# A change to a kernel

A Trainium2 kernel in raw Bass. Each change is traced through the code before it is run; then its result is given, and at the end why.

## The inputs

From the reference program:

~~~python
D_MODEL = 1024
BATCH = 1
SEQ = 1024
DEPTH = 1
DEC_BATCH = 8
DEC_SEQ = 8
PAST_LEN = 8192
PAGE_SIZE = 128
MIX_WIDTH = D_MODEL
WIDTH_A = MIX_WIDTH // 2
WIDTH_B = MIX_WIDTH - WIDTH_A
CHUNK = 128
HEADS_A = 8
HEAD_DIM_A = WIDTH_A // HEADS_A
POOL_WINDOWS = (2, 4, 8, 16)
POOL_GROUPS = len(POOL_WINDOWS)
POOL_GROUP_DIM = WIDTH_B // POOL_GROUPS
POOL_HIST = max(POOL_WINDOWS) - 1
PROJ_WIDTH = 2 * WIDTH_A + WIDTH_B
N_MEM = 256
X_HEADS = 4
X_HEAD_DIM = D_MODEL // X_HEADS
N_EXPERT_GROUPS = 4
EXPERTS_PER_GROUP = 4
N_EXPERTS = N_EXPERT_GROUPS * EXPERTS_PER_GROUP
TOP_K_INNER = 2
D_EXPERT = D_MODEL // 4
EPS = 1e-6
kernel_name = "hymba_gmlp_pool_hmoe_step"
~~~

The reference program's inputs, by name, type and shape:

~~~text
x_prompt: float32 [1, 1024, 1024]
x_sample: float32 [8, 8, 1024]
cache_mem_k: float32 [1, 8, 256, 4, 256]
cache_mem_v: float32 [1, 8, 256, 4, 256]
state_pool: float32 [1, 8, 15, 512]
mem_prompt: float32 [1, 256, 1024]
g_mix: float32 [1, 1024]
w_in: float32 [1, 1024, 1536]
g_v: float32 [1, 512]
w_s: float32 [1, 8, 128, 128]
b_s: float32 [1, 8, 128]
w_pool: float32 [1, 4, 128, 128]
s_pool: float32 [1, 512]
w_out: float32 [1, 1024, 1024]
g_mem: float32 [1024]
g_xattn: float32 [1, 1024]
w_xq: float32 [1, 1024, 1024]
w_xk: float32 [1, 1024, 1024]
w_xv: float32 [1, 1024, 1024]
w_xo: float32 [1, 1024, 1024]
g_ffn: float32 [1, 1024]
w_group: float32 [1, 1024, 4]
b_group: float32 [1, 4]
w_router: float32 [1, 1024, 16]
b_router: float32 [1, 16]
w_gate: float32 [1, 16, 1024, 256]
w_up: float32 [1, 16, 1024, 256]
w_down: float32 [1, 16, 256, 1024]
g_final: float32 [1024]
~~~

## The kernel

This version passes the check below. Parts that the changes do not touch are left out, as marked.

~~~python
from contextlib import ExitStack
import numpy as np
import concourse.bass as bass
from concourse import mybir
F32 = mybir.dt.float32
I32 = mybir.dt.int32
BF16 = mybir.dt.bfloat16
F32R = mybir.dt.float32r
ALU = mybir.AluOpType
ACT = mybir.ActivationFunctionType
AX_X = mybir.AxisListType.X
ds = bass.ds
P = 128
D = 1024
KC = D // P
# ... lines 16 to 18 left out
NT = SEQ // P + 1
TS = NT - 1
WA = 512
HA, DHA = 8, 64
# ... lines 23 to 26 left out
MC = NM // P
XH, XD = 4, 256
DC = XD // P
EG, EE = 4, 4
NE = EG * EE
FE = 256
FC = FE // P
EPS = 1e-6
PAIRS = 2 * (SEQ + ROWS_S)
NTILE = (PAIRS + NE * (P - 1)) // P
MIN_TILES = -(-PAIRS // P)
NL2 = EG + NE
# ... lines 39 to 45 stand in the diff
NCST = 4 + NT + NTAB + NE + P + 2 * NT
WHOLE = 1.5 * 2 ** 23
KB = 1024
X_AT = 182 * KB + 768
# ... lines 50 to 87 left out
def bcast(ap, n):
    return ap.rearrange("p (a o) -> p a o", o=1).to_broadcast([ap.shape[0], ap.shape[1], n])
def bcast4(ap, n):
    return ap.rearrange("p a (b o) -> p a b o", o=1).to_broadcast([ap.shape[0], ap.shape[1], ap.shape[2], n])
def front_stage(nc, io, keep, base, x1_dram, kt_dram, vt_dram):
    sem = Sems(nc, keep["all"], "f")
    def at(n, s, kb, d=F32):
        return nc.alloc_sbuf_tensor_at("f_" + n, s, d, offset=base + int(kb * KB))
    ps, ident, nhalf, gcol = keep["ps"], keep["ident"], keep["nhalf"], keep["gcol"]
# ... lines 97 to 103 left out
    W = 160
# ... lines 105 to 114 left out
    junk, junkv = at("junk", [P, D], W + 52, BF16), at("junkv", [P, WA], W + 54, BF16)
    mixed = at("mixed", [P, WA], W + 55)
    bias = at("bias", [P, 2, HA], W + 57)
    st = at("st", [P, 24], W + 57.25)
# ... lines 119 to 126 left out
    c_ld, m_ld, wk0_ld, win_ld = sem("c_ld"), sem("m_ld", MC), sem("wk0_ld", 2), sem("win_ld", 3)
    rg_ld, x_ld, mix_ld, band_ld = sem("rg_ld", 2), sem("x_ld", 3), sem("mix_ld"), sem("band_ld")
    rhi_ok, rlo_ok, whi_ok, wlo_ok = (sem(n) for n in ("rhi_ok", "rlo_ok", "whi_ok", "wlo_ok"))
    const_ok, kv_ps, nat_ok, kT_ps, kT_ok = (sem(n) for n in ("const_ok", "kv_ps", "nat_ok", "kT_ps", "kT_ok"))
    k_st, v_st, kT_st, vT_ps, vT_ok = sem("k_st"), sem("v_st", 2), sem("kT_st"), sem("vT_ps"), sem("vT_ok")
    (sq_ok, r_ok, tr_ps, hTh_ok, hT_ok, v_ps, z_ps, u_ps, vg_ok, vsq_ok, vr_ok, v_ok, z_ok,
     u_ok, pool_ps, mix_ps, mixed_ok, poolT_ok, a_ok, y_ps, aT_ps, yh_ok, ah_ok, y_ok, aT_ok, out_ps, x1_ok) = (
        sem(n) for n in ("sq_ok", "r_ok", "tr_ps", "hTh_ok", "hT_ok", "v_ps", "z_ps",
                         "u_ps", "vg_ok", "vsq_ok", "vr_ok", "v_ok", "z_ok", "u_ok", "pool_ps", "mix_ps", "mixed_ok",
                         "poolT_ok", "a_ok", "y_ps", "aT_ps", "yh_ok", "ah_ok", "y_ok", "aT_ok", "out_ps", "x1_ok"))
    x1_st, cv_st, smp_st = sem("x1_st", 3), sem("cv_st"), sem("smp_st")
    WIN = (1, 2, 0)
    ORD = [TS] + list(range(TS))
# ... lines 140 to 143 left out
    def sp_program(sp, start_attention):
# ... lines 145 to 219 left out
    def pool_program(pool):
        pool.memset(ident[:, :], 0.0).then_inc(const_ok, 1)
        pool.memset(nhalf[:, :], -0.5).then_inc(const_ok, 1)
        pool.wait_ge(const_ok, 2)
        pool.affine_select(out=ident[:, :], in_=ident[:, :], compare_op=ALU.not_equal, fill=1.0, base=0,
                           pattern=[[-1, P]], channel_multiplier=1).then_inc(const_ok, 1)
        def rms(c, n, width, ok):
            pool.tensor_scalar(st[:, c + 1:c + 2], st[:, c:c + 1], 1.0 / width, EPS, ALU.mult, ALU.add).then_inc(ok, 1)
            pool.wait_ge(ok, 2 * n + 1)
            pool.tensor_tensor(st[:, c + 2:c + 3], st[:, c + 1:c + 2], nhalf[:, :], ALU.pow).then_inc(ok, 1)
        for m in range(MC):
            pool.wait_ge(sq_ok, m + 1)
            rms(4 * m, m, D, r_ok)
        def x_rms(s):
            pool.wait_ge(sq_ok, MC + s + 1)
            if s >= 2:
                pool.wait_ge(vg_ok, s - 1)
                pool.wait_ge(z_ok, s - 1)
                pool.wait_ge(u_ok, s - 1)
            rms(8 + 4 * (s % 2), MC + s, D, r_ok)
        x_rms(0)
        pool.wait_ge(mix_ld, 16 * 9)
        pool.affine_select(out=wsTs[:, :, :], in_=wsTs[:, :, :], compare_op=ALU.is_ge, fill=0.0, base=0,
                           pattern=[[0, HA], [1, ROWS_S]], channel_multiplier=-1).then_inc(const_ok, 1)
        pool.tensor_tensor(w_pool[:, :, :].rearrange("p g n -> p (g n)"), w_pool[:, :, :].rearrange("p g n -> p (g n)"),
                           mixed[:, :], ALU.mult).then_inc(const_ok, 1)
        pool.affine_select(out=wsT[:, :, :], in_=wsT[:, :, :], compare_op=ALU.is_ge, fill=0.0, base=0,
                           pattern=[[0, HA], [1, P]], channel_multiplier=-1).then_inc(const_ok, 1)
        for s in range(NT):
            if s + 1 < NT:
                x_rms(s + 1)
            pool.wait_ge(vsq_ok, s + 1)
            if s >= 1:
                pool.wait_ge(v_ok, s)
            rms(16, s, WA, vr_ok)
            if s == TS or s == 0:
                pool.wait_ge(v_ok, s + 1)
                dst = io["chunk_v_p"] if s else io["chunk_v_s"]
                pool.dma_start(dst, v[0:P if s else ROWS_S, :]).then_inc(cv_st, 16)
                pool.wait_ge(z_ok, s + 1)
                if s:
                    pool.dma_start(io["pool_p"], z[s % 2][P - HIST:P, :]).then_inc(smp_st, 16)
                else:
                    pool.dma_start(io["pool_s"][:, HIST - NL:HIST, :], z[0][0:ROWS_S, :]).then_inc(smp_st, 16)
    def act_program(act, start_attention):
# ... lines 265 to 293 left out
        def square(s):
            act.wait_ge(x_ld[s % 3], 16 * (s // 3 + 1))
            act.wait_ge(sq_ok, MC + s)
            if s >= 2:
                act.wait_ge(r_ok, 2 * (MC + s) - 2)
            act.activation(junk[:, :], xin[:, s % 3, :], ACT.Square,
                           accum_out=st[:, 8 + 4 * (s % 2):9 + 4 * (s % 2)]).then_inc(sq_ok, 1)
# ... lines 301 to 373 left out
    def dve_program(dve, start_attention):
# ... lines 375 to 460 left out
    def pe_program(pe, start_attention):
# ... lines 462 to 484 left out
        def turn(s):
            pe.wait_ge(x_ld[s % 3], 16 * (s // 3 + 1))
            pe.wait_ge(hT_ok, 2 * KC + s) if s else pe.wait_ge(kT_ok, MC)
            for c in range(KC):
                last = pe.transpose(ps[:, c // 4, c % 4 * P:(c % 4 + 1) * P], xin[:, s % 3, c * P:(c + 1) * P],
                                    ident[:, :])
            last.then_inc(tr_ps, 1)
# ... lines 492 to 537 left out
        def out(s):
            pe.wait_ge(aT_ok, s + 1)
            for h in range(2):
                if h == 0 and s >= 1:
                    pe.wait_ge(x1_ok, 2 * s - 1)
                if s == 0:
                    pe.wait_ge(rlo_ok, 4 * (5 + h))
                hi, lo = PLACE[4 + h][1:]
                last = split_product(pe, ps[:, 7 if h == 0 else 5, :],
                                     [((cTh[:, c, :], cTl[:, c, :]), (hi[:, c, :], lo[:, c, :])) for c in range(KC)])
                last.then_inc(out_ps, 1)
# ... lines 549 to 569 left out
        for s in range(NT + 1):
# ... lines 571 to 585 left out
            if s < NT:
# ... lines 587 to 591 left out
                if s >= 1:
                    pe.wait_ge(u_ok, s)
                project(s, 2, 2, u_ps)
            if s + 1 < NT:
                turn(s + 1)
# ... lines 597 to 603 stand in the diff
    F = keep["front"]
    sem = Sems(nc, keep["all"], "t")
    def at(n, s, kb, d=F32):
        return nc.alloc_sbuf_tensor_at("t_" + n, s, d, offset=base + int(kb * KB))
    X, ps, ident, nhalf = (keep[n] for n in ("x", "ps", "ident", "nhalf"))
# ... lines 609 to 623 left out
    VT = at("VT", [P, KC, NM], 210.75)
# ... lines 625 to 631 stand in the diff
    keep["attention_ld"] = [(q, 16 * 4) for q in kv_ld] + [(x_ld[0], 16 * 3), (x_ld[1], 16 * 4)]
    th_ps, hTh_ok, hT_ok, sq_ok, r_ok, zero_ok = (F[n] for n in ("tr_ps", "hTh_ok", "hT_ok", "sq_ok", "r_ok", "const_ok"))
    TH0, HT0 = MC + NT, 2 * KC + NT
    (hS_ok, qS_ps, qS_ok, qT_ps, qT_ok, fold_ps, fh_ok, fl_ok, ks_ps, max_ok, nb_ok, exp_ok, inv_ok,
     p_ok, tp_ps, pS_ok, pv_ps, oS_ok, oT_ps, oT_ok, outS_ps, sc_ps, pTh_ok, pT_ok, out_ps,
     x2_ok) = (sem(n) for n in (
# ... lines 638 to 677 left out
    def sp_program(sp):
        def load_x(t, which):
            sp.dma_start(X[:, t, :], x1_dram[t * P:(t + 1) * P, :]).then_inc(x_ld[which], 16)
# ... lines 681 to 690 left out
        for t in range(3, 7):
# ... lines 692 to 700 stand in the diff
        pool.memset(qT[:, :, :, :], 0.0).then_inc(zero_ok, 1)
        for n in range(NT):
            pool.wait_ge(sq_ok, TH0 + n + 1)
            pool.tensor_scalar(st[:, 4 * n + 1:4 * n + 2], st[:, 4 * n:4 * n + 1], 1.0 / D, EPS, ALU.mult,
                               ALU.add).then_inc(r_ok, 1)
            pool.wait_ge(r_ok, 2 * TH0 + 2 * n + 1)
            pool.tensor_tensor(st[:, 4 * n + 2:4 * n + 3], st[:, 4 * n + 1:4 * n + 2], nhalf[:, :],
                               ALU.pow).then_inc(r_ok, 1)
            if n == 0:
                pool.wait_ge(r_ok, 2 * TH0 + 2)
                pool.wait_ge(F["out_ps"], 2 * NT)
                for g in range(2):
                    rows = slice(g * ROWS_S, (g + 1) * ROWS_S)
# ... lines 714 to 726 stand in the diff
            act.wait_ge(fold_ps, k + 1)
            if k < KC:
                if k == 0:
                    act.wait_ge(zero_ok, 6 + 1)
                act.activation(WKh[:, k, :], wide(fold_bank(k)), ACT.Identity, scale=gxs[:, k:k + 1]).then_inc(fh_ok, 1)
            else:
                if k == KC + 4:
                    act.wait_ge(zero_ok, 6 + 4)
                act.copy(VWh[k - KC][:, :], wide(fold_bank(k))).then_inc(fh_ok, 1)
        def exps(k, bank, out, scale):
            act.wait_ge(nb_ok, k + 1)
            c = XH * (k % 3)
            for h in range(XH):
                last = act.activation(out[:, h * NM:(h + 1) * NM], wide(bank)[:, h * NM:(h + 1) * NM], ACT.Exp,
                                      bias=sm[:, 1, c + h:c + h + 1], scale=scale,
# ... lines 742 to 774 left out
        act.wait_ge(r_ok, 2 * TH0 + 4)
        exps(2, 2, E, st[:, 6:7])
        hi_hT(1)
        for t in range(TS + 1):
            if t >= 1:
                act.wait_ge(tp_ps, 2 + t)
                if t >= 2:
                    act.wait_ge(out_ps, 2 * (t - 1))
                act.copy(pTh[:, :, :], turned(4)).then_inc(pTh_ok, 1)
            if 1 <= t < TS:
                act.wait_ge(tp_ps, 2 + t)
                act.wait_ge(r_ok, 2 * TH0 + 2 * t + 4)
                exps(2 + t, 2, E, st[:, 4 * t + 6:4 * t + 7])
            if 1 <= t and t + 1 < TS:
# ... lines 789 to 801 stand in the diff
            if k < KC:
# ... lines 803 to 876 left out
        last.then_inc(x2_ok, 1)
        lo_hT(1)
        for t in range(TS + 1):
# ... lines 880 to 882 left out
            if 1 <= t < TS:
                maxima(2 + t, 2, (sc_ps, 2 * t + 2))
            if 1 <= t and t + 1 < TS:
# ... lines 886 to 905 stand in the diff
            pe.wait_ge(hT_ok, HT0)
            for c in range(KC):
                last = pe.transpose(ps[:, 0, c * ROWS_S:(c + 1) * ROWS_S], xS[0:ROWS_S, c * P:(c + 1) * P],
                                    ident[0:ROWS_S, 0:ROWS_S])
            last.then_inc(th_ps, 1)
        else:
            pe.wait_ge(hS_ok, 1)
            pe.wait_ge(wq_ld, 32)
            for c in range(KC):
                for g in range(2):
# ... lines 916 to 922 stand in the diff
                pe.wait_ge(F["x1_ok"], 2 * NT)
# ... lines 924 to 927 left out
            elif k == NF - 1:
                pe.wait_ge(hT_ok, HT0 + 1)
# ... lines 930 to 982 left out
        def turn(t):
            pe.wait_ge(x_ld[0 if t < 3 else 1 if t < 7 else 2], (48, 64, 16)[0 if t < 3 else 1 if t < 7 else 2])
            pe.wait_ge(hT_ok, HT0 + t) if t else pe.wait_ge(fl_ok, 14)
            for c in range(KC):
                last = pe.transpose(ps[:, c // 4, c % 4 * P:(c % 4 + 1) * P], X[:, t, c * P:(c + 1) * P], ident[:, :])
            last.then_inc(th_ps, 1)
        def scores(t, n):
            if n == 0:
                pe.wait_ge(hT_ok, HT0 + t + 1)
                pe.wait_ge(exp_ok, 2 + t) if t else pe.wait_ge(oT_ok, 1)
            split_product(pe, ps[:, 2 + n, :], [((hTh[t % 2][:, c, :], hTl[t % 2][:, c, :]), (WKh[:, c, n * 512:(n + 1) * 512],
                                                                               WKl[:, c, n * 512:(n + 1) * 512]))
                                                for c in range(KC)]).then_inc(sc_ps, 1)
# ... lines 996 to 1001 stand in the diff
        def out(t, n):
            pe.wait_ge(pT_ok, t + 1)
            if t:
                pe.wait_ge(x2_ok, 2 * t + n)
            elif n == 0:
                pe.wait_ge(x2_ok, 1)
            split_product(pe, ps[:, 6 + n, :], [((pTh[:, j, :], pTl[:, j, :]), (VWh[j][:, n * 512:(n + 1) * 512],
                                                                               VWl[j][:, n * 512:(n + 1) * 512]))
                                                for j in range(KC)]).then_inc(out_ps, 1)
# ... lines 1011 to 1044 left out
        last.then_inc(outS_ps, 1)
        pe.wait_ge(fl_ok, NF)
        turn(1)
        for t in range(TS):
            if t + 1 < TS:
                scores(t + 1, 0)
            turn_probs(t)
            if t + 1 < TS:
# ... lines 1053 to 1062 stand in the diff
        nonlocal top
        top -= -(-int(np.prod(shape[1:])) * 4 // 64) * 64
# ... lines 1065 to 1071 stand in the diff
    sb("tok", [P, NT])
    sb("pad", [P, 2])
# ... lines 1074 to 1080 stand in the diff
        sp.dma_start(dst, src).then_inc(keep["rc_ld"], 16)
    keep["routing_loads"] = len(consts)
def load_piece(sp, io, keep, n, p):
    at = n % RING * FC * D
    sp.dma_start(keep["raw"][p][:, at:at + FC * D], io["w_e"][n * P:(n + 1) * P, p * FC * D:(p + 1) * FC * D]).then_inc(
        keep["w_ld"][p], 16)
def routing_stage(nc, io, keep, base, h_dram, acc_dram):
    sem = Sems(nc, keep["all"], "r")
    X, ps, ident, nhalf, xs = (keep[n] for n in ("x", "ps", "ident", "nhalf", "xs"))
    WT, IDX, TAB, GATE = (keep[n] for n in ("wt", "idx", "tab", "gate"))
    A_ = keep["att"]
    K2 = 2 * NT
    NTHR = NT
# ... lines 1094 to 1101 stand in the diff
        size = int(np.prod(s[1:])) * (2 if d == BF16 else 4)
        t = nc.alloc_sbuf_tensor_at("r_" + n, s, d, offset=place[part])
# ... lines 1104 to 1114 stand in the diff
    HS = sb("c", "HS", [P, NT, EE])
    m = {n: sb("c", n, [P, NT]) for n in ("gmax", "gsum", "gp", "kg", "k1", "k2", "m1", "m2", "dm", "ex", "den", "rden")}
# ... lines 1117 to 1133 left out
    te, te2 = sb("b", "te", [P, NTAB, NE], BF16), nc.alloc_sbuf_tensor_at("r_te2", [P, NTAB, NE], F32, offset=base + 20 * KB)
    irow_b = sb("a", "irow_b", [P, P], BF16)
# ... lines 1136 to 1145 stand in the diff
    thr = cst[:, 4:4 + NTHR]
    c = 4 + NTHR
# ... lines 1148 to 1156 stand in the diff
            t = ORD[n]
            sp.wait_ge(A_["x2_ok"], 2 * n + 1)
            sp.dma_start(acc_dram[t * P:(t + 1) * P, :], X[:, t, :]).then_inc(keep["acc_st"], 16)
        for n in range(TS - 1):
            store(n)
        sp.wait_ge(A_["sc_ps"], 2 * TS)
        for n in range(RING):
            for p in (1, 2):
                if n:
                    sp.wait_ge(keep["w_ld"][p], 16 * n)
                load_piece(sp, io, keep, n, p)
        sp.wait_ge(A_["out_ps"], 2 * TS)
        for n in range(RING):
            if n:
                sp.wait_ge(keep["w_ld"][0], 16 * n)
            load_piece(sp, io, keep, n, 0)
        sp.wait_ge(xs_ok, NT)
        for n in range(TS - 1, NT):
# ... lines 1175 to 1239 stand in the diff
        act.wait_ge(A_ok, 1)
        act.activation(An[:, 1, :, :], A[:, :, :], ACT.Identity, scale=p1).then_inc(pA_ok, 1)
# ... lines 1242 to 1279 stand in the diff
        for n in range(NT):
            last = pe.matmul(ps[:, 6, (n + 1) * NE:(NT + 1) * NE].rearrange("p (t e) -> p t e", e=NE), ones_b[:, :],
                             Ms[:, n:n + 1, :].to_broadcast([P, NT - n, NE]), start=False, stop=(n == NT - 1))
        last.then_inc(cnt_ps, 1)
        pe.wait_ge(nA_ok, 1)
        pe.wait_ge(pA_ok, 1)
        for i in range(K2):
            pe.wait_ge(big_ok, i + 1)
            last = pe.matmul(ps[:, 7, 0:2 * NTILE].rearrange("p (a n) -> p a n", a=2), big_b[:, i, :], An[:, :, i, :],
                             start=(i == 0), stop=(i == K2 - 1))
        last.then_inc(idx_ps, 1)
    def pe_gates(pe):
        pe.wait_ge(G_ok, 1)
        for i in range(K2):
            last = pe.matmul(ps[:, 4, 0:3 * NTILE].rearrange("p (a n) -> p a n", a=3), big_b[:, i, :], G[:, :, i, :],
# ... lines 1295 to 1310 stand in the diff
            count[0] += 1
            ins.then_inc(step_ok, 1)
# ... lines 1313 to 1319 stand in the diff
        for i in range(2):
# ... lines 1321 to 1327 stand in the diff
            then(v(t4a[:, :, :], x, bcast(top, 4), ALU.is_equal))
            then(v(t4a[:, :, :], t4a[:, :, :], f4, ALU.mult))
# ... lines 1330 to 1332 left out
        v(d4[:, :, :], GL, bcast(m["gmax"][:, :], 4), ALU.subtract).then_inc(d_ok, 1)
# ... lines 1334 to 1405 left out
    def dve_tables(dve):
# ... lines 1407 to 1425 left out
        dve.wait_ge(gate_ps, 1)
        then(dve.tensor_copy(GATE[:, :], ps[:, 4, 0:NTILE]))
# ... lines 1428 to 1434 stand in the diff
        pe.matmul(out, xh, wl, start=False, stop=False)
        last = pe.matmul(out, xl, wh, start=False, stop=(n == len(pairs) - 1))
    return last
def experts_stage(nc, io, keep, h_dram, acc_dram):
    PIECE = FC * D
    assert 2 * PIECE == KC * 2 * FE
    sem = Sems(nc, keep["all"], "e")
    def at(n, s, kb, d=F32):
        return nc.alloc_sbuf_tensor_at("e_" + n, s, d, offset=keep["base"] + int(kb * KB))
    ps, ident, IDX, IDXR, IDXF, TAB, GATE, X, st = (
        keep[n] for n in ("ps", "ident", "idx", "idxr", "idxf", "tab", "gate", "x", "ast"))
    Wh, Wl, raw, w_ld = keep["Wh"], keep["Wl"], keep["raw"], keep["w_ld"]
    xTh, xTl = ([at(f"xT{n}{i}", [P, KC, P], 144 + 8 * i + (0 if n == "h" else 4), F32R) for i in range(2)] for n in "hl")
    xg, ring = keep["xg"], X[:, 0:4, :]
    aTh, aTl = (at(f"aT{n}", [P, FC, P], 176 if n == "h" else 177, F32R) for n in "hl")
    sg = at("sg", [P, FE], 178)
    nhalf = keep["nhalf"]
    done, gf = X[:, 4:4 + DONE, :], X[:, TS - 1, :]
    junk = at("junk", [P, D], 172, BF16)
    x_ld, a_ld, y_st, acc_st = sem("x_ld", XG), sem("a_ld"), sem("y_st"), keep["acc_st"]
# ... lines 1455 to 1461 stand in the diff
                         "y_ok"))
    turned = ps[:, 0:2, :].rearrange("p b (c t) -> p (b c) t", t=P)
# ... lines 1464 to 1469 left out
    def end(eng, e, row=3):
# ... lines 1471 to 1481 left out
    def sp_program(sp):
# ... lines 1483 to 1493 left out
    def pool_program(pool):
# ... lines 1495 to 1509 left out
        def scatter(j):
            pool.wait_ge(y_ok, 2 * j + 2)
            if j:
                pool.wait_ge(y_st, 16 * j)
# ... lines 1514 to 1521 stand in the diff
        def factors(j):
            c = 3 * (j % 2)
            pool.wait_ge(sq_ok, SQ0 + j + 1)
            pool.tensor_scalar(st[:, c + 1:c + 2], st[:, c:c + 1], 1.0 / D, EPS, ALU.mult, ALU.add).then_inc(r_ok, 1)
            pool.wait_ge(r_ok, 2 * SQ0 + 2 * j + 1)
            pool.tensor_tensor(st[:, c + 2:c + 3], st[:, c + 1:c + 2], nhalf[:, :], ALU.pow).then_inc(r_ok, 1)
        def finish(j, signal):
            pool.wait_ge(f_ok, j - EARLY + 1)
            if j > EARLY and signal is f_st:
                pool.wait_ge(f_st, 16 * (j - EARLY))
# ... lines 1532 to 1555 left out
    def act_program(act):
# ... lines 1557 to 1573 left out
        def square(j):
            act.wait_ge(y_ok, 2 * j + 2)
            act.wait_ge(sq_ok, SQ0 + j)
            if j >= EARLY + 2:
                act.wait_ge(f_ok, j - EARLY - 1)
            c = 3 * (j % 2)
            act.activation(junk[:, :], ring[:, j % 4, :], ACT.Square, accum_out=st[:, c:c + 1]).then_inc(sq_ok, 1)
# ... lines 1581 to 1600 left out
    def dve_program(dve, tables):
# ... lines 1602 to 1662 left out
    def pe_program(pe, gates):
        def turn(j, like):
            pe.wait_ge(x_ld[j % XG], 16 * (j // XG) + 16)
            if like >= 1:
                pe.wait_ge(xT_ok, j)
            for c in range(KC):
                last = pe.transpose(ps[:, c // 4, c % 4 * P:(c % 4 + 1) * P], xg[:, j % XG, c * P:(c + 1) * P],
                                    ident[:, :])
            last.then_inc(tr_ps, 1)
# ... lines 1672 to 1720 left out
def build(nc, io):
# ... lines 1722 to 1724 left out
    h_dram = nc.dram_tensor("h_rows", [NT * P, D], F32, kind="Internal").ap()
    acc_dram = nc.dram_tensor("acc_rows", [NT * P, D], F32, kind="Internal").ap()
    with ExitStack() as ctx:
        sb = lambda c, n, s, d=F32: c.enter_context(nc.sbuf_tensor(n, s, d))
        keep = {"all": ctx}
        keep["ps"] = ctx.enter_context(nc.psum_tensor("ps", [P, 8, 512], F32))
        keep["ident"] = sb(ctx, "ident", [P, P])
        keep["nhalf"] = sb(ctx, "nhalf", [P, 1])
        keep["gcol"] = sb(ctx, "gcol", [P, 4 * KC + NG])
        keep["ast"], keep["asm"], keep["gxs"] = sb(ctx, "ast", [P, 4 * NT]), sb(ctx, "asm", [P, 3, 3 * XH]), sb(ctx, "gxs", [P, KC])
        base = -(-nc.sbuf_base // 64) * 64
        x_at = base + X_AT
# ... lines 1737 to 1744 stand in the diff
        keep["idxr"] = nc.alloc_sbuf_tensor_at("idxr", [P, NTILE], I32, offset=x_at - 1216)
        keep["idxf"] = nc.alloc_sbuf_tensor_at("idxf", [P, NTILE], I32, offset=x_at - 1344)
        keep["tab"] = nc.alloc_sbuf_tensor_at("tab", [P, 5, NTAB], I32, offset=x_at - 1088)
        routing_buffers(nc, x_at - 1344, keep)
        keep["base"] = base
        for i, (n, d) in enumerate((("Wh", F32R), ("Wl", F32R), ("raw", F32))):
# ... lines 1751 to 1760 stand in the diff
        with nc.Block() as block:
            @block.sync
            def _(sp):
                front[0](sp, att[0][0])
                att[0][1](sp)
                route[0](sp)
                experts[0](sp)
# ... lines 1768 to 1775 stand in the diff
                front[2](act, att[2][0])
                att[2][1](act, route[2][0])
                route[2][1](act)
# ... lines 1779 to 1791 left out
def kernel(**inputs):
    import concourse.bacc as bacc
    from concourse.bass_utils import run_bass_kernel_spmd
    np_in = {k: np.asarray(v) for k, v in inputs.items()}
    nc = bacc.Bacc("TRN2", target_bir_lowering=False, num_devices=1, dynamic_dma_scratch_size=4096)
    arrays, io = {}, {}
    def give(name, a):
        a = np.ascontiguousarray(a)
        arrays["in_" + name] = a
        io[name] = nc.dram_tensor("in_" + name, a.shape, mybir.dt.from_np(a.dtype), kind="ExternalInput").ap()
# ... lines 1802 to 1811 left out
    gcol = np.concatenate([np_in[n].reshape(KC, P).T for n in ("g_mem", "g_mix", "g_xattn", "g_ffn")]
# ... lines 1813 to 1843 left out
    give("vc", vc.reshape(NB, P, 2 * D))
    give("g_ffn", np_in["g_ffn"])
    give("g_final", np_in["g_final"].reshape(1, D))
# ... lines 1847 to 1855 stand in the diff
    order = np.r_[TS, np.arange(TS)]
    give("cst", np.concatenate([np.arange(4, 0, -1), [-1], P * np.arange(1, NT), np.arange(NTAB),
                                np.diff(at, prepend=0), np.arange(P), np.tile(order, 2)]).astype(f)[None])
# ... lines 1859 to 1872 left out
        io[n] = nc.dram_tensor("out_" + n, s, F32, kind="ExternalOutput").ap().rearrange(views[n])
# ... lines 1874 to 1877 left out
~~~

## The check

Each version is built for the chip and then run in the instruction-level simulator with its race detector on. The run must end, and the outputs must be finite and agree with the reference within bounds. A version can fail by a data race, a semaphore race, a deadlock, NaN or inf, wrong values, a read of memory that it has not written, or a refusal by the build. The simulator fills memory that was never written with NaN and refuses most reads of bytes that still belong to an earlier tile.

## Change 1, to the kernel above

~~~diff
--- before.py
+++ after.py
@@ -39,7 +39,7 @@
 RING = 3
 XG = 3
 DONE = 3
-XS = 6
+XS = 2
 NLP = P // 4
 EARLY = EG
 NTAB = NTILE + 2
@@ -597,7 +597,7 @@
             if s >= 1:
                 out(s - 1)
     keep["front"] = dict(c_ld=c_ld, v_ps=v_ps, z_ps=z_ps, u_ps=u_ps, y_ps=y_ps, aT_ps=aT_ps, out_ps=out_ps, x1_ok=x1_ok, x1_st=x1_st, kT_st=kT_st, cv_st=cv_st,
-                         smp_st=smp_st, tr_ps=tr_ps, hTh_ok=hTh_ok, hT_ok=hT_ok, sq_ok=sq_ok, r_ok=r_ok, const_ok=const_ok, u_ok=u_ok, yh_ok=yh_ok, junk=junk)
+                         smp_st=smp_st, tr_ps=tr_ps, hTh_ok=hTh_ok, hT_ok=hT_ok, sq_ok=sq_ok, r_ok=r_ok, vsq_ok=vsq_ok, vr_ok=vr_ok, aT_ok=aT_ok, const_ok=const_ok, u_ok=u_ok, yh_ok=yh_ok, junk=junk)
     return sp_program, pool_program, act_program, dve_program, pe_program
 def attention_stage(nc, io, keep, base, x1_dram, kt_dram, vt_dram):
     SCALE = float(XD) ** -0.5
@@ -625,7 +625,7 @@
     hTh, hTl = ([at(f"hT{n}{i}", [P, KC, P], (160, 12)[i] + (0 if n == "h" else 4), F32R) for i in range(2)] for n in "hl")
     E = at("E", [P, D], 170)
     pTh, pTl = at("pTh", [P, KC, P], 4, F32R), at("pTl", [P, KC, P], 8, F32R)
-    junk = [at(f"junk{i}", [P, D], (170, 178)[i], BF16) for i in range(2)]
+    junk = [at(f"junk{i}", [P, D], (170, 168)[i], BF16) for i in range(2)]
     st, sm, gxs = keep["ast"], keep["asm"], keep["gxs"]
     wq_ld, wqT_ld, xS_ld, kt_ld, vt_ld, wo_ld = (sem(n) for n in ("wq_ld", "wqT_ld", "xS_ld", "kt_ld", "vt_ld", "wo_ld"))
     kv_ld, x_ld = sem("kv_ld", 4), sem("x_ld", 3)
@@ -692,9 +692,9 @@
             load_x(t, 1)
         sp.wait_ge(fold_ps, NF)
         load_x(7, 2)
-        sp.wait_ge(sq_ok, TH0 + NT)
+        sp.wait_ge(x2_ok, 1)
         load_routing_buffers(sp, io, keep)
-    def pool_program(pool):
+    def pool_program(pool, row_factors):
         pool.wait_ge(F["c_ld"], 16)
         pool.tensor_scalar(gxs[:, :], gx, SCALE, None, ALU.mult).then_inc(zero_ok, 1)
         pool.wait_ge(F["u_ps"], NT)
@@ -714,13 +714,20 @@
                     pool.wait_ge(zero_ok, 6 + 2 + g)
                     pool.tensor_copy(xS2[rows, :], xS[rows, g * 512:(g + 1) * 512]).then_inc(zero_ok, 1)
                 pool.wait_ge(zero_ok, 6 + 4)
+            if n >= 3:
+                row_factors(pool, n - 3)
+        for n in range(NT - 3, TS):
+            row_factors(pool, n)
     def act_early(act):
         act.wait_ge(xS_ld, 32)
         act.wait_ge(sq_ok, TH0)
         act.activation(F["junk"][:, :], xS[:, :], ACT.Square, accum_out=st[:, 0:1]).then_inc(sq_ok, 1)
-    def act_program(act, start_routing):
+    def act_program(act, routing):
+        row_square, row_turned, row_logits = routing
         def square(t):
             act.wait_ge(x_ld[0 if t < 3 else 1 if t < 7 else 2], (48, 64, 16)[0 if t < 3 else 1 if t < 7 else 2])
+            if t == 2:
+                act.wait_ge(outS_ps, 1)
             act.wait_ge(sq_ok, TH0 + t + 1)
             act.activation(junk[t >= 2][:, :], X[:, t, :], ACT.Square, accum_out=st[:, 4 * t + 4:4 * t + 5]).then_inc(sq_ok, 1)
         def fold_hi(k):
@@ -789,13 +796,17 @@
                 hi_hT(t + 1)
             if t + 2 < TS:
                 square(t + 2)
-            if t == TS - 1:
-                start_routing(act)
+            if t >= 1:
+                row_turned(act, t - 1)
+                row_logits(act, t - 1)
+            if t < TS:
+                row_square(act, t)
     def dve_early(dve):
         dve.wait_ge(th_ps, TH0 + 1)
         dve.tensor_tensor(hS[:, :, :], ps[:, 0, :].rearrange("p (c r) -> p c r", r=ROWS_S), bcast(gx, ROWS_S),
                           ALU.mult).then_inc(hS_ok, 1)
-    def dve_program(dve, scaled):
+    def dve_program(dve, routing):
+        scaled, listed = routing
         def fold_lo(k):
             dve.wait_ge(fh_ok, k + 1)
             b = fold_bank(k)
@@ -886,20 +897,15 @@
                 lo_hT(t + 1)
             if 1 <= t < TS:
                 normalise(2 + t, E[:, :])
-            if t == TS - 1:
-                scaled(dve, 0)
-                scaled(dve, 1)
-            if t == TS:
-                for n in range(2, XS):
-                    scaled(dve, n)
             if t >= 1:
                 for h in range(2):
-                    if t == TS and h == 1:
-                        scaled(dve, XS)
-                        scaled(dve, XS + 1)
                     dve.wait_ge(out_ps, 2 * (t - 1) + h + 1)
                     x = X[:, t - 1, h * 512:(h + 1) * 512]
                     dve.tensor_tensor(x, x, ps[:, 6 + h, :], ALU.add).then_inc(x2_ok, 1)
+            if t >= 2:
+                listed(dve, t - 2)
+            if t < TS:
+                scaled(dve, t)
     def pe_early(pe, part):
         if part == 0:
             pe.wait_ge(xS_ld, 32)
@@ -916,7 +922,8 @@
                     last = pe.matmul(ps[g * ROWS_S:(g + 1) * ROWS_S, 1, :], hS[:, c, :], w_q[:, c, g * 512:(g + 1) * 512],
                                      start=(c == 0), stop=(c == KC - 1))
             last.then_inc(qS_ps, 1)
-    def pe_program(pe, turn_scaled):
+    def pe_program(pe, routing):
+        row_turn, row_logits, row_list = routing
         def fold(k):
             b = fold_bank(k)
             if k == 0:
@@ -996,6 +1003,10 @@
         def turn_probs(t):
             pe.wait_ge(p_ok, 3 + t)
             pe.wait_ge(pT_ok, t) if t else pe.wait_ge(oT_ok, 2)
+            if t:
+                pe.wait_ge(keep["lgT_ok"], t)
+            if t >= 2:
+                pe.wait_ge(keep["lgS_ok"], t - 1)
             for j in range(KC):
                 last = pe.transpose(ps[:, 4 + j // 4, j % 4 * P:(j % 4 + 1) * P], E[:, j * P:(j + 1) * P], ident[:, :])
             last.then_inc(tp_ps, 1)
@@ -1053,10 +1064,12 @@
                 scores(t + 1, 1)
             if t + 2 < TS:
                 turn(t + 2)
-            if t == TS - 1:
-                turn_scaled(pe, 0)
-            for n in range(2):
-                out(t, n)
+            out(t, 0)
+            row_turn(pe, t)
+            out(t, 1)
+            row_logits(pe, t)
+            if t:
+                row_list(pe, t - 1)
     return ((sp_early, sp_program), pool_program, (act_early, act_program), (dve_early, dve_program), (pe_early, pe_program))
 def routing_buffers(nc, top, keep):
     def sb(name, shape):
@@ -1065,7 +1078,7 @@
         keep[name] = nc.alloc_sbuf_tensor_at("r_" + name, shape, F32, offset=top)
     sb("gffn", [P, D])
     sb("wr", [P, KC, NLP])
-    sb("bcol", [P, 1])
+    sb("brow", [P, NL2])
     sb("stack", [P, NL2])
     sb("before", [P, P])
     sb("cst", [P, NCST])
@@ -1074,7 +1087,7 @@
     keep["rc_ld"] = Sems(nc, keep["all"], "r")("c_ld")
 def load_routing_buffers(sp, io, keep):
     consts = [(keep["gffn"][:, :], io["g_ffn"].to_broadcast([P, D])), (keep["wr"][:, :, :], io["w_r"]),
-              (keep["bcol"][:, :], io["b_r"]), (keep["stack"][:, :], io["stack"]), (keep["before"][:, :], io["before"]),
+              (keep["brow"][:, :], io["b_r"].to_broadcast([P, NL2])), (keep["stack"][:, :], io["stack"]), (keep["before"][:, :], io["before"]),
               (keep["cst"][:, :], io["cst"].to_broadcast([P, NCST])), (keep["tok"][:, :], io["tok"]),
               (keep["pad"][:, :], io["pad"])]
     for dst, src in consts:
@@ -1094,8 +1107,8 @@
     LATER = 16.0
     IDXR, IDXF = keep["idxr"], keep["idxf"]
     ORD = [TS] + list(range(TS))
-    gffn, wr, bcol, stack, before, cst, tok, pad, c_ld = (
-        keep[n] for n in ("gffn", "wr", "bcol", "stack", "before", "cst", "tok", "pad", "rc_ld"))
+    gffn, wr, brow, stack, before, cst, tok, pad, c_ld = (
+        keep[n] for n in ("gffn", "wr", "brow", "stack", "before", "cst", "tok", "pad", "rc_ld"))
     place = {"a": base + 144 * KB, "b": base + 32 * KB, "c": base + 56 * KB}
     upto = {"a": base + 160 * KB, "b": base + 48 * KB, "c": base + 72 * KB}
     def sb(part, n, s, d=F32):
@@ -1104,11 +1117,12 @@
         place[part] += -(-size // 64) * 64
         assert place[part] <= upto[part]
         return t
-    hT = [nc.alloc_sbuf_tensor_at(f"r_hT{i}", [P, KC, P], F32, offset=base + (12 + 4 * i) * KB) for i in range(2)]
-    lgT = sb("a", "lgT", [P, NT, P])
+    hT = nc.alloc_sbuf_tensor_at("r_hT", [P, KC, P], F32, offset=base)
+    lgT = [nc.alloc_sbuf_tensor_at(f"r_lgT{i}", [P, P], F32, offset=base + 28 * KB + 512 * i) for i in range(2)]
+    lgS = nc.alloc_sbuf_tensor_at("r_lgS", [P, NT, NL2], F32, offset=base + 29 * KB)
+    st = nc.alloc_sbuf_tensor_at("r_st", [P, 4 * NT], F32, offset=base + 30 * KB - 256)
+    junk = nc.alloc_sbuf_tensor_at("r_junk", [P, D], BF16, offset=base + 30 * KB)
     ones_b, before_b = sb("a", "ones_b", [P, P], BF16), sb("a", "before_b", [P, P], BF16)
-    junk = sb("a", "junk", [P, D], BF16)
-    st = sb("a", "st", [P, 4 * NT])
     big_b = sb("b", "big_b", [P, K2, P], BF16)
     d4, t4a, t4b, G1, sel = (sb("c", n, [P, NT, 4]) for n in ("d4", "t4a", "t4b", "G1", "sel"))
     H = sb("c", "H", [P, 2, NT, EE])
@@ -1136,10 +1150,10 @@
     nrow_b, second = sb("a", "nrow_b", [P, K2], BF16), sb("a", "second", [P, K2])
     sec = sb("c", "sec", [P, NTILE])
     ones_ok, h_st = sem("ones_ok"), keep["h_st"]
-    sq_ok, r_ok, tr_ps, hT_ok = (keep["front"][n] for n in ("sq_ok", "r_ok", "tr_ps", "hT_ok"))
-    SQ0, HT0 = MC + 2 * NT, 2 * KC + NT + TS
-    (xs_ok, lg_ps, lgT_ok, lgt_ps, bf_ok, step_ok, d_ok, e_ok, M_ok, cnt_ps, A_ok, pA_ok, nA_ok, big_ok, idx_ps, G_ok,
-     gate_ps) = (sem(n) for n in ("xs_ok", "lg_ps", "lgT_ok", "lgt_ps", "bf_ok", "step_ok", "d_ok", "e_ok", "M_ok", "cnt_ps",
+    sq_ok, r_ok, tr_ps, hT_ok, wr_ok = (keep["front"][n] for n in ("vsq_ok", "vr_ok", "aT_ps", "aT_ok", "const_ok"))
+    lgT_ok, lgS_ok = keep["lgT_ok"], keep["lgS_ok"]
+    (xs_ok, lg_ps, lgt_ps, bf_ok, step_ok, d_ok, e_ok, M_ok, cnt_ps, A_ok, pA_ok, nA_ok, big_ok, idx_ps, G_ok,
+     gate_ps) = (sem(n) for n in ("xs_ok", "lg_ps", "lgt_ps", "bf_ok", "step_ok", "d_ok", "e_ok", "M_ok", "cnt_ps",
                                   "A_ok", "pA_ok", "nA_ok", "big_ok", "idx_ps", "G_ok", "gate_ps"))
     idx_ok, routed = keep["idx_ok"], keep["routed"]
     fall4 = cst[:, 0:4]
@@ -1148,9 +1162,8 @@
     itile = cst[:, c:c + NTAB]
     c += NTAB
     moves, irow, nrow, p1 = cst[:, c:c + NE], cst[:, c + NE:c + NE + P], cst[:, c + NE + P:c + NE + P + K2], pad[:, 1:2]
-    BT = lambda n: slice(4, 6) if n % 2 else slice(0, 2)
-    logit = lambda n: ps[:, (2, 3, 6)[n % 3], 0:P]
-    lg = ps[:, 7, 0:NT * NL2].rearrange("p (t n) -> p t n", n=NL2)
+    logit, row = ps[:, 4, 0:P], ps[:, 5, 0:NL2]
+    lg = lgS[:, :, :]
     rank, total = ps[:, 6, 0:NT * NE].rearrange("p (t e) -> p t e", e=NE), ps[:, 6, NT * NE:(NT + 1) * NE]
     def sp_program(sp):
         def store(n):
@@ -1175,65 +1188,52 @@
             store(n)
         sp.wait_ge(keep["acc_st"], 16 * NT)
         sp.dma_start(X[:, TS - 1, :], io["g_final"].to_broadcast([P, D])).then_inc(keep["front"]["c_ld"], 16)
+    def row_factors(pool, n):
+        pool.wait_ge(sq_ok, NT + n + 1)
+        pool.tensor_scalar(st[:, 4 * n + 1:4 * n + 2], st[:, 4 * n:4 * n + 1], 1.0 / D, EPS, ALU.mult, ALU.add).then_inc(
+            r_ok, 1)
+        pool.wait_ge(r_ok, 2 * NT + 2 * n + 1)
+        pool.tensor_tensor(st[:, 4 * n + 2:4 * n + 3], st[:, 4 * n + 1:4 * n + 2], nhalf[:, :], ALU.pow).then_inc(r_ok, 1)
     def pool_program(pool):
         pool.wait_ge(A_["sc_ps"], 2 * TS)
         pool.memset(ones_b[:, :], 1.0).then_inc(ones_ok, 1)
-        for n in range(NT):
-            pool.wait_ge(sq_ok, SQ0 + n + 1)
-            pool.tensor_scalar(st[:, 4 * n + 1:4 * n + 2], st[:, 4 * n:4 * n + 1], 1.0 / D, EPS, ALU.mult,
-                               ALU.add).then_inc(r_ok, 1)
-            pool.wait_ge(r_ok, 2 * SQ0 + 2 * n + 1)
-            pool.tensor_tensor(st[:, 4 * n + 2:4 * n + 3], st[:, 4 * n + 1:4 * n + 2], nhalf[:, :],
-                               ALU.pow).then_inc(r_ok, 1)
-    AHEAD = XS
-    def square(act, n):
-        act.wait_ge(sq_ok, SQ0 + n)
+        row_factors(pool, TS)
+    def row_square(act, n):
+        if n:
+            act.wait_ge(sq_ok, NT + n)
         act.wait_ge(A_["x2_ok"], 2 * n + 1)
         act.activation(junk[:, :], X[:, ORD[n], :], ACT.Square, accum_out=st[:, 4 * n:4 * n + 1]).then_inc(sq_ok, 1)
-    def act_early(act):
-        act.wait_ge(A_["sc_ps"], 2 * TS)
-        for n in range(AHEAD):
-            square(act, n)
+    def row_turned(act, n):
+        act.wait_ge(tr_ps, NT + n + 1)
+        if n >= 1:
+            act.wait_ge(lg_ps, n)
+        act.copy(hT[:, :, :], ps[:, 4:6, :].rearrange("p b (c t) -> p (b c) t", t=P)).then_inc(hT_ok, 1)
+        act.wait_ge(xs_ok, n + 1)
+        act.dma_start(h_dram[ORD[n] * P:(ORD[n] + 1) * P, :], xs[n % XS]).then_inc(h_st[n % XS], 16)
+    def row_logits(act, n):
+        act.wait_ge(lg_ps, n + 1)
+        if n >= 2:
+            act.wait_ge(lgt_ps, n - 1)
+        act.copy(lgT[n % 2][:, :], logit).then_inc(lgT_ok, 1)
     def act_program(act):
-        def copy_logits(n):
-            act.wait_ge(lg_ps, n + 1)
-            act.activation(lgT[:, n, :], logit(n), ACT.Identity, bias=bcol[:, :]).then_inc(lgT_ok, 1)
-        def store(n):
-            act.wait_ge(xs_ok, n + 1)
-            act.dma_start(h_dram[ORD[n] * P:(ORD[n] + 1) * P, :], xs[n % XS]).then_inc(h_st[n % XS][0], 16)
-        act.wait_ge(c_ld, 16 * keep["routing_loads"])
-        for n in range(3):
-            store(n)
-        square(act, XS)
-        for n in range(NT):
-            act.wait_ge(tr_ps, SQ0 + n + 1)
-            if n >= 2:
-                act.wait_ge(lg_ps, n - 1)
-            act.copy(hT[n % 2][:, :, :], ps[:, BT(n), :].rearrange("p b (c t) -> p (b c) t", t=P)).then_inc(hT_ok, 1)
-            if n == 0:
-                for q in range(3, XS):
-                    store(q)
-                square(act, XS + 1)
-                act.copy(before_b[:, :], before[:, :]).then_inc(bf_ok, 1)
-                act.copy(irow_b[:, :], irow).then_inc(bf_ok, 1)
-            if n == 1:
-                store(XS)
-                square(act, XS + 2)
-            if n == 2:
-                store(XS + 1)
-            if n == NT - 1:
-                store(XS + 2)
-            if n >= 2:
-                copy_logits(n - 2)
-        copy_logits(NT - 2)
-        copy_logits(NT - 1)
+        row_square(act, TS)
+        row_turned(act, TS)
+        act.copy(before_b[:, :], before[:, :]).then_inc(bf_ok, 1)
+        act.copy(irow_b[:, :], irow).then_inc(bf_ok, 1)
+        row_logits(act, TS)
         act.wait_ge(d_ok, 1)
         act.activation(t4b[:, :, :], d4[:, :, :], ACT.Exp).then_inc(e_ok, 1)
         act.wait_ge(A_["out_ps"], 2 * TS)
-        for q, stored in h_st[XS - 2:]:
-            act.wait_ge(q, stored + 16)
+        act.wait_ge(lg_ps, NT)
+        for q in range(XS):
+            act.wait_ge(h_st[q], 16 * len(range(q, NT, XS)))
+        act.wait_ge(lgt_ps, NT)
+        act.wait_ge(e_ok, 1)
         for p in range(2):
             act.wait_ge(keep["w_ld"][p], 16)
+            if p == 1:
+                act.wait_ge(M_ok, 1)
+                act.wait_ge(d_ok, 2)
             act.copy(keep["Wh"][p][:, 0:FC * D], keep["raw"][p][:, 0:FC * D]).then_inc(keep["hi_ok"][p], 1)
         act.wait_ge(d_ok, 2)
         act.activation(m["ex"][:, :], m["dm"][:, :], ACT.Exp).then_inc(e_ok, 1)
@@ -1242,38 +1242,35 @@
         act.activation(warm[:, :], nhalf[:, :], ACT.Silu)
         act.wait_ge(keep["w_ld"][2], 16)
         act.copy(keep["Wh"][2][:, 0:FC * D], keep["raw"][2][:, 0:FC * D]).then_inc(keep["hi_ok"][2], 1)
-    def turn(pe, n):
-        pe.wait_ge(xs_ok, n + 1)
+    def row_turn(pe, n):
+        pe.wait_ge(A_["x2_ok"], 2 * n + 1)
+        if n >= 1:
+            pe.wait_ge(hT_ok, NT + n)
+            pe.wait_ge(lgT_ok, n)
         if n >= 2:
-            pe.wait_ge(hT_ok, HT0 + n - 1)
+            pe.wait_ge(lgS_ok, n - 1)
         for c in range(KC):
-            last = pe.transpose(ps[:, BT(n).start + c // 4, c % 4 * P:(c % 4 + 1) * P], xs[n % XS][:, c * P:(c + 1) * P],
-                                ident[:, :])
+            last = pe.transpose(ps[:, 4 + c // 4, c % 4 * P:(c % 4 + 1) * P], X[:, ORD[n], c * P:(c + 1) * P], ident[:, :])
         last.then_inc(tr_ps, 1)
+    def row_logits_ps(pe, n):
+        pe.wait_ge(hT_ok, NT + n + 1)
+        if n == 0:
+            pe.wait_ge(wr_ok, 6 + 5)
+        for c in range(KC):
+            g = c % 4 * NLP
+            last = pe.matmul(logit[g:g + NLP, :], wr[:, c, :], hT[:, c, :], start=(c < 4), stop=(c >= 4))
+        last.then_inc(lg_ps, 1)
+    def row_list(pe, n):
+        pe.wait_ge(lgT_ok, n + 1)
+        if n >= 1:
+            pe.wait_ge(lgS_ok, n)
+        pe.matmul(row, lgT[n % 2][:, :], stack[:, :], start=True, stop=True).then_inc(lgt_ps, 1)
     def pe_program(pe):
-        def logits(n):
-            pe.wait_ge(hT_ok, HT0 + n + 1)
-            if n >= 3:
-                pe.wait_ge(lgT_ok, n - 2)
-            elif n == 2:
-                pe.wait_ge(A_["x2_ok"], 2 * TS + 1)
-            for c in range(KC):
-                g = c % 4 * NLP
-                last = pe.matmul(logit(n)[g:g + NLP, :], wr[:, c, :], hT[n % 2][:, c, :], start=(c < 4), stop=(c >= 4))
-            last.then_inc(lg_ps, 1)
-        def turn_logits(n):
-            pe.wait_ge(lgT_ok, n + 1)
-            pe.matmul(ps[:, 7, n * NL2:(n + 1) * NL2], lgT[:, n, :], stack[:, :], start=True, stop=True).then_inc(lgt_ps, 1)
-        pe.wait_ge(c_ld, 16 * keep["routing_loads"])
+        row_turn(pe, TS)
+        row_logits_ps(pe, TS)
+        row_list(pe, TS - 1)
+        row_list(pe, TS)
         pe.wait_ge(ones_ok, 1)
-        for n in range(1, NT):
-            turn(pe, n)
-            logits(n - 1)
-            if n >= 3:
-                turn_logits(n - 3)
-        logits(NT - 1)
-        for n in range(NT - 3, NT):
-            turn_logits(n)
         pe.wait_ge(bf_ok, 2)
         pe.wait_ge(M_ok, 1)
         pe.matmul(ps[:, 6, 0:(NT + 1) * NE], before_b[:, :], Ms[:, :, :].rearrange("p t e -> p (t e)"), start=True, stop=False)
@@ -1295,16 +1292,20 @@
                              start=(i == 0), stop=(i == K2 - 1))
         last.then_inc(gate_ps, 1)
     def scaled(dve, n):
-        dve.wait_ge(r_ok, 2 * SQ0 + 2 * n + 2)
         if n == 0:
             dve.wait_ge(c_ld, 16 * keep["routing_loads"])
-        if n == 2:
-            dve.wait_ge(A_["tp_ps"], 2 + TS)
+            gcol = keep["gcol"][:, 3 * KC:4 * KC]
+            dve.tensor_tensor(wr[:, :, :], wr[:, :, :], bcast(gcol, NLP), ALU.mult).then_inc(wr_ok, 1)
+        dve.wait_ge(r_ok, 2 * NT + 2 * n + 2)
         if n >= XS:
-            dve.wait_ge(tr_ps, SQ0 + n - XS + 1)
-            dve.wait_ge(h_st[n % XS][0], h_st[n % XS][1] + 16)
+            dve.wait_ge(h_st[n % XS], 16 * (n // XS))
         dve.scalar_tensor_tensor(out=xs[n % XS], in0=X[:, ORD[n], :], scalar=st[:, 4 * n + 2:4 * n + 3],
                                  in1=gffn[:, :], op0=ALU.mult, op1=ALU.mult).then_inc(xs_ok, 1)
+    def listed(dve, n):
+        dve.wait_ge(lgt_ps, n + 1)
+        dve.wait_ge(r_ok, 2 * NT + 2 * n + 2)
+        dve.scalar_tensor_tensor(out=lgS[:, n, :], in0=row, scalar=st[:, 4 * n + 2:4 * n + 3], in1=brow[:, :],
+                                 op0=ALU.mult, op1=ALU.add).then_inc(lgS_ok, 1)
     count = [0]
     def then_of(dve):
         def then(ins):
@@ -1313,7 +1314,9 @@
             dve.wait_ge(step_ok, count[0])
         return then
     def dve_program(dve):
-        scaled(dve, NT - 1)
+        scaled(dve, TS)
+        listed(dve, TS - 1)
+        listed(dve, TS)
         then = then_of(dve)
         v, r = dve.tensor_tensor, dve.tensor_reduce
         dve.memset(Ms[:, NT, :], 0.0)
@@ -1321,7 +1324,7 @@
             dve.memset(scan[i][:, 0:NE], 0.0)
         for k in range(2):
             then(dve.tensor_scalar(MR[:, k, :, NE], tok[:, :], -1.0, 1000.0, ALU.add, ALU.mult))
-        dve.wait_ge(lgt_ps, NT)
+        dve.wait_ge(lgS_ok, NT)
         GL, EL = lg[:, :, 0:EG], lg[:, :, EG:NL2].rearrange("p t (g e) -> p t g e", e=EE)
         f4 = fall4.rearrange("p (o n) -> p o n", o=1).to_broadcast([P, NT, 4])
         def first_of(out, x, top, km):
@@ -1428,7 +1431,8 @@
         then(v(GATE[:, :], GATE[:, :], ps[:, 4, NTILE:2 * NTILE], ALU.add))
         v(GATE[:, :], GATE[:, :], ps[:, 4, 2 * NTILE:3 * NTILE], ALU.add).then_inc(routed, 1)
         dve.wait_ge(routed, 1)
-    return sp_program, pool_program, (act_early, act_program), (scaled, dve_program, dve_tables), (turn, pe_program, pe_gates)
+    return (sp_program, (row_factors, pool_program), ((row_square, row_turned, row_logits), act_program),
+            ((scaled, listed), dve_program, dve_tables), ((row_turn, row_logits_ps, row_list), pe_program, pe_gates))
 def split_product(pe, out, pairs):
     for n, ((xh, xl), (wh, wl)) in enumerate(pairs):
         pe.matmul(out, xh, wh, start=(n == 0), stop=False)
@@ -1455,7 +1459,7 @@
     g_ld, G0 = keep["front"]["c_ld"], 16
     f_ok, f_st, end_st = sem("f_ok"), sem("f_st"), keep["end_st"]
     sq_ok, r_ok = (keep["front"][n] for n in ("sq_ok", "r_ok"))
-    SQ0 = MC + 3 * NT - EARLY
+    SQ0 = MC + 2 * NT - EARLY
     hi_ok, lo_ok, idx_ok, routed = keep["hi_ok"], sem("lo_ok", 3), keep["idx_ok"], keep["routed"]
     tr_ps, xTh_ok, xT_ok, gu_ps, sg_ok, a_ok, aT_ps, aTh_ok, aT_ok, dn_ps, y_ok = (
         sem(n) for n in ("tr_ps", "xTh_ok", "xT_ok", "gu_ps", "sg_ok", "a_ok", "aT_ps", "aTh_ok", "aT_ok", "dn_ps",
@@ -1514,8 +1518,8 @@
             pool.indirect_dma_start(acc_dram[:, :], bass.IndirectOffsetOnAxis(ap=IDXR[:, j:j + 1], axis=0),
                                     ring[:, j % 4, :], None, bounds_check=NT * P - 1, oob_is_err=False).then_inc(y_st, 16)
         pool.wait_ge(idx_ok, 1)
-        for n, (q, stored) in enumerate(keep["h_st"]):
-            pool.wait_ge(q, stored + 16 * len(range(n, NT, XS)))
+        for n, q in enumerate(keep["h_st"]):
+            pool.wait_ge(q, 16 * len(range(n, NT, XS)))
         for j in range(XG):
             fetch(j)
         pool.wait_ge(routed, 1)
@@ -1737,8 +1741,7 @@
         assert x_at + NT * D * 4 <= nc.sbuf_usable_end
         keep["x"] = nc.alloc_sbuf_tensor_at("x", [P, NT, D], F32, offset=x_at)
         keep["xg"] = nc.alloc_sbuf_tensor_at("xg", [P, XG, D], F32, offset=base + 160 * KB)
-        keep["xs"] = [keep["xg"][:, i, :] for i in range(XG)] + [
-            nc.alloc_sbuf_tensor_at(f"xs{i}", [P, D], F32, offset=base + (20 + 4 * i) * KB)[:, :] for i in range(XS - XG)]
+        keep["xs"] = [nc.alloc_sbuf_tensor_at(f"xs{i}", [P, D], F32, offset=base + (20 + 4 * i) * KB)[:, :] for i in range(XS)]
         keep["gate"] = nc.alloc_sbuf_tensor_at("gate", [P, NTILE], F32, offset=x_at - 128)
         keep["wt"] = nc.alloc_sbuf_tensor_at("wt", [P, 2, NT], F32, offset=x_at - 256)
         keep["idx"] = nc.alloc_sbuf_tensor_at("idx", [P, NTILE], I32, offset=x_at - 384)
@@ -1751,10 +1754,10 @@
             keep[n] = [nc.alloc_sbuf_tensor_at(f"{n}{p}", [P, RING * FC * D], d, offset=base + (3 * min(i, 1) + p) * 24 * KB)
                        for p in range(3)]
         sem = Sems(nc, ctx, "k")
-        keep["w_ld"], keep["hi_ok"], keep["h_st"] = sem("w_ld", 3), sem("hi_ok", 3), sem("h_st", XG)
+        keep["w_ld"], keep["hi_ok"], keep["h_st"] = sem("w_ld", 3), sem("hi_ok", 3), sem("h_st", XS)
+        keep["lgT_ok"], keep["lgS_ok"] = sem("lgT_ok"), sem("lgS_ok")
         keep["acc_st"], keep["idx_ok"], keep["routed"], keep["end_st"] = sem("acc_st"), sem("idx_ok"), sem("routed"), sem("end_st", 2)
         front = front_stage(nc, io, keep, base, x1_dram, kt_dram, vt_dram)
-        keep["h_st"] = [(q, 0) for q in keep["h_st"]] + [(q, 16 * NT // 3) for q in keep["front"]["x1_st"]]
         att = attention_stage(nc, io, keep, base, x1_dram, kt_dram, vt_dram)
         route = routing_stage(nc, io, keep, base, h_dram, acc_dram)
         experts = experts_stage(nc, io, keep, h_dram, acc_dram)
@@ -1768,8 +1771,8 @@
             @block.gpsimd
             def _(pool):
                 front[1](pool)
-                att[1](pool)
-                route[1](pool)
+                att[1](pool, route[1][0])
+                route[1][1](pool)
                 experts[1](pool)
             @block.scalar
             def _(act):
@@ -1847,9 +1850,7 @@
     w_r = np.zeros((D, NLP), f)
     w_r[:, 0:NL2] = np.concatenate([np_in["w_group"][0], np_in["w_router"][0]], axis=1)
     give("w_r", chunks(w_r))
-    b_r = np.zeros((P, 1), f)
-    b_r[0:NL2, 0] = np.concatenate([np_in["b_group"][0], np_in["b_router"][0]])
-    give("b_r", b_r)
+    give("b_r", np.concatenate([np_in["b_group"][0], np_in["b_router"][0]])[None])
     give("stack", np.tile(np.eye(NLP, dtype=f)[:, 0:NL2], (P // NLP, 1)))
     give("before", np.triu(np.ones((P, P), f), 1))
     at = np.arange(NE) % RING * FC * D
~~~

### Trace

Step 1. The hunks in order.
- XS 6→2.
- keep["front"] also exports vsq_ok, vr_ok, aT_ok.
- Attention junk[1] moves from 178 to 168 KB.
- SP loads the routing constants after x2_ok 1. The pool gains row_factors.
- ACT: square(2) waits outS_ps. row_turned, row_logits and row_square enter the loop.
- DVE: listed and scaled enter the loop.
- PE: turn_probs waits lgT_ok and lgS_ok. row_turn, row_logits and row_list run on banks 4 and 5.
- bcol becomes brow.
- r_hT at 0, lgT at 28, lgS at 29, st at 29.75, junk at 30 KB. Semaphores are renamed onto front ones.
- ACT end waits before the Wh copies. PE transposes X instead of xs. wr is multiplied by gcol.
- SQ0 in the experts, the h_st list, xs at 20 and 24 KB, and host b_r.

Step 2. Sizes. NT=9, TS=8, KC=8, NL2=20, NLP=32. The routing buffers take 4096+1024+128+128+512+896+64+64 = 6912 bytes below x_at−1344 = 185792, so they start at 178880 (174.69 KB). E ends at 174 KB. Old junk[1] at 178 would collide with the earlier load; at 168 to 170 it does not. lgS takes 720 bytes from 29 KB and ends before st at 29.75 KB. Attention's owners of 0–4 and 20–32 KB are in left-out lines, so their last reads cannot be checked here.

Step 3. Semaphore bases. vsq_ok ends the front at 9 and vr_ok at 18 by `rms(16, s, WA, vr_ok)`. `row_factors` waits NT+n+1 and 2*NT+2n+1: n=0 gives 10 and 19, n=8 gives 18 and 35. aT_ok reaches 9, from `out(s)` waiting s+1. const_ok: 6 from the front, gxs 7, qT 8, two xS2 copies 10, and the wr product 11, which PE awaits as `6 + 5`. Could the DVE increment meet the pool's wait for 10? ACT's exps(2) needs r_ok 2*TH0+4, which the pool produces after that wait, and SP loads the constants only once the sample stage ends. The printed order supports this count. Experts' SQ0 drops by NT, matching the nine squares moved off sq_ok.

Step 4. Does the interleaving lock up? Trip 0: PE runs row_logits(0), which needs ACT's row_turned(0) in ACT trip 1. That trip first needs tp_ps 3 (turn_probs(0)), scores(1) and turn(2), all issued earlier in PE trip 0, and xs_ok 1 from DVE trip 0. scaled(0) needs row_factors(0), at pool n=3, which needs square(2) and row_square(0), both ACT trip 0. Middle, t=4: turn_probs(4) needs lgT_ok 4 (row_logits(3), ACT trip 4) and lgS_ok 3 (listed(2), DVE trip 4); listed(2) needs row_list(2), PE trip 3. Last: row_turn(8) needs hT_ok 17, lgT_ok 8, lgS_ok 7, all made by trip 8. No cycle appears.

Step 5. PSUM. row_turn(t) follows out(t,0), whose pT_ok t+1 says banks 4 and 5 were evacuated. The logits overwrite bank 4 after hT_ok NT+n+1. row_list(t−1) writes bank 5 while ACT may read bank 4, which is a different bank. listed reads bank 5 before the next transpose through lgS_ok. In the logits, each 32-partition quadrant gets its own start on c<4; the Trainium skill's PSUM page makes the bits per bank and quadrant, so the four groups stay apart.

Step 6. Values and operands. hT holds raw X, wr carries g_ffn from gcol columns 24 to 32, and `listed` forms row*r+brow: the same logits. DVE takes a single PSUM tensor there. stack is [P,20] against a [P,P] lgT, giving [P,20]. PE reads wr and stack after wr_ok, which DVE raised after c_ld; ACT's reads of before and irow follow xs_ok. All are written before use.

Step 7. xs with two slots. scaled(2) waits h_st[0] ≥ 16, and scaled(8) waits h_st[0] ≥ 64 after stores 0, 2, 4, 6. Only one store per semaphore is in flight, as the DMA page requires. PE no longer reads xs, so dropping the tr_ps wait is harmless for xs.

Step 8. Wh overwrites. Wh[0] at 0–8 KB follows lg_ps 9, the last read of r_hT. Wh[1] at 24–32 KB follows the h_st totals, lgt_ps 9, M_ok 1 and d_ok 2, covering xs[1], lgT and the visible lgS use. te2 at 20 KB now shares with xs[0]; its writing lines are left out.

Step 9. PE's read has moved from xs to `X[:, ORD[n], ...]`. Who overwrites X next? ORD[8]=7=TS−1, and SP ends with `sp.dma_start(X[:, TS - 1, :], io["g_final"]...)`. What holds that DMA until row_turn(8) has read X[:,7,:]? SP's waits before it are sc_ps 16, the w_ld values, out_ps 16, xs_ok 9, x2_ok 15 and 17, and acc_st 144.
- out_ps 16 is raised by out(7,1), issued on PE before row_turn(8).
- xs_ok 9 comes from scaled(8), which waits r_ok 36 (row_factors(8), from row_square(8)) and h_st[0] 64 (store of row 6). row_square(8) precedes row_turned(8) on ACT, so it carries nothing of aT_ps 18.
- acc_st counts SP's own stores, which also only read X.
None follows the completion of row_turn(8). PE may stand at its hT_ok 17, lgT_ok 8 or lgS_ok 7 wait while the others proceed. Previously xs_ok covered the last compute readers of X[:,7,:], since PE turned xs. Now a DMA write and a TensorE read of X[:,7,:] have no ordering between them.

Step 10. Other overwrites of X, the ring X[0:4] and done X[4:7], follow the tables and routed, which depend on lgS_ok 9 and thus on every row_turn. They are ordered.

Step 11. Weighing. The counts, deadlock order, PSUM reuse and arithmetic hold in the printed lines. The g_final load against row_turn(8) is unordered on every schedule in the happens-before sense, even if the DMA usually lands late and the values come out right. Unseen owners of 0–4 and 20–32 KB are a lesser risk, also of race kind. The forecast is a reported data race on X[:,7,:].

Verdict before the run: it fails with a data race (chance of passing: 10 in 100).

### Result

The version failed with a data race.

~~~text
RaceCondition: Single-core race (core 0)
WRITE(x_49) without proper synchronization with prior op READ(x_49) which is PE instruction #2936, but this WRITE is only synchronized with PE instructions through #2935. The current op is SDMA packets on HWDGE queue of SP (qSPDynamicHW) engines 0,1,2,3,4,5,6,7,8,9,10,11,12,13,14,15 (#116 on engine 0).
Prior Instruction I-12748 :  PE Matmult wait:S[k_lgS_ok]>=7 out=[dt.float32@ps_set+2048:[[4096, 128], [1, 128]]] in=[dt.float32@ident_set:[[128, 128], [1, 128]], dt.float32@x_49_set+7168:[[9216, 128], [1, 128]]] start_tensor_calc=True stop_tensor_calc=True is_transpose=True tile_size=(128, 128) tile_position=(0, 0) 
Current Instruction I-423 :  SP DMACopy wait:S[k_acc_st]>=144 out=[dt.float32@x_49_set+7168:[[9216, 128], [1, 1024]]] in=[dt.float32@in_g_final_set:[[0, 128], [1, 1024]]] queue=qSPDynamicHW mode=Copy oob_is_err=True cce_op=AluOpType.bypass single_packet=False ant_dge_precooked=True  update:S[f_c_ld]+=16
~~~

## Trying a fix

Step 9 found it: #2936 is the first transpose of `row_turn(8)`, reading row 7 at `x_49_set+7168`, and I-423 is the `g_final` load over it. `tr_ps` reaches 18 with that turn, so SP needs that wait at the load.

~~~diff
--- before.py
+++ after.py
@@ -1188,4 +1188,5 @@
             store(n)
         sp.wait_ge(keep["acc_st"], 16 * NT)
+        sp.wait_ge(tr_ps, 2 * NT)
         sp.dma_start(X[:, TS - 1, :], io["g_final"].to_broadcast([P, D])).then_inc(keep["front"]["c_ld"], 16)
     def row_factors(pool, n):
~~~

`tr_ps` is the front's `aT_ps`: 9 from the front, then one per `row_turn`, so 18 follows the last transpose and nothing printed raises it further. `row_turn(8)` needs nothing that SP issues after this wait, so no cycle is expected. The remaining risk is a second race, likely around `te2` at 20 KB against the last store from `xs[0]`, whose ordering lies in left-out lines. Chance of passing: 82 in 100.

The patched version passed the check.

The run confirms that the wait for `tr_ps` 18 removes the reported race and brings no deadlock in the simulator; the patched version was not run on a chip. It cures the fault, since 18 is reached exactly when the last transpose of `row_turn(8)` completes. It gives up only the overlap of the `g_final` load with that turn. The risk named at `te2` rested on left-out lines, and no race showed there.

## Why change 1 failed

The deciding rule, from the Trainium skill's overview, is that engines meet only through semaphores, so an overwrite needs a semaphore path from the completion of every earlier reader on another engine. Before the change PE turned `xs`, and `xs_ok` covered DVE's read of X. One increment on the last transpose is enough, since the skill's TensorE page says that MATMULs complete in program order. The hazard is real on a chip too; the store's round trip likely makes it rare there (not run).

The trace in hindsight. Step 9 decided it, with the pair and the missing wait as reported. One sentence in it is false: "PE may stand at its hT_ok 17, lgT_ok 8 or lgS_ok 7 wait while the others proceed". ACT runs `row_turned(7)` and `row_logits(7)` before `row_square(8)`, and DVE runs `listed(6)` before `scaled(8)`, so all three values are already raised when `xs_ok` reaches 9. What is missing is proof that PE's reads have finished. Steps 2 and 8 left the owners of 0–4 and 20–32 KB and `te2`'s writers to left-out lines; the patched version's pass settles those doubts for the simulator.

To carry over. When a reader is moved from a copied buffer to the source buffer, list every later overwrite of the source and check that its waits follow, directly or through a chain of semaphores, the completion of the new reader's last read. A wait that covered the engine making the copy does not by itself cover the engine that now reads the source.
